# A change to a kernel

A Trainium2 kernel in raw Bass. Each change is traced through the code before it is run; then its result is given, and at the end why.

## The inputs

From the reference program:

~~~python
D_MODEL = 1024
BATCH = 1
SEQ = 256
DEPTH = 2
HEAD_DIM = 64
ROPE_THETA = 10000.0
RET_HEADS = 4
RET_DK = 64
RET_DV = 64
RET_CHUNK = 128
SWA_Q_HEADS = 6
SWA_KV_HEADS = 2
SWA_WINDOW = 128
SWA_BLOCK = 128
MLA_HEADS = 6
MLA_Q_RANK = 384
MLA_KV_RANK = 256
MLA_NOPE = 64
MLA_ROPE = 32
MLA_V = 64
MLA_BLOCK = 128
RET_W = RET_HEADS * RET_DV
SWA_W = SWA_Q_HEADS * HEAD_DIM
MLA_W = MLA_HEADS * MLA_V
D_MIX = RET_W + SWA_W + MLA_W
IN_SIZES = (
    RET_HEADS * RET_DK,
    RET_HEADS * RET_DK,
    RET_W,
    RET_W,
    SWA_Q_HEADS * HEAD_DIM,
    SWA_KV_HEADS * HEAD_DIM,
    SWA_KV_HEADS * HEAD_DIM,
    MLA_Q_RANK,
    MLA_KV_RANK,
    MLA_ROPE,
)
IN_COLS = sum(IN_SIZES)
N_EXPERTS = 16
N_GROUPS = 4
EXPERTS_PER_GROUP = N_EXPERTS // N_GROUPS
TOP_K = 2
D_EXPERT = 256
DEEPNORM_ALPHA = (2 * DEPTH) ** 0.25
DEEPNORM_BETA = (8 * DEPTH) ** -0.25
LN_EPS = 1e-5
RMS_EPS = 1e-6
NEG_INF = -1e30
N_HEADS = 8
N_KV_HEADS = 2
GQA_GROUP = N_HEADS // N_KV_HEADS
def setup_inputs(seed=0):
    out = dict(first_inputs(seed))
    for name, value in second_inputs(seed + 1).items():
        if name != "x":
            out[name + "_2"] = value
    return out
def setup_inputs(seed=0):
    import zlib
    import numpy as np
    out = dict(_drawn_inputs(seed))
    spreads = {}
    factors = {'ret_gn_w': 8.0,
     'swa_sinks': 8.0,
     'mla_q_norm_w': 5.607,
     'mla_kv_norm_w': 5.541,
     'b_gate_2': 8.0,
     'attn_sink_2': 23.925}
    for name, (base, spread) in spreads.items():
        noise = np.random.default_rng([zlib.crc32(name.encode()), seed]).standard_normal(out[name].shape)
        drawn = base * np.exp(spread * noise) if base else spread * noise
        out[name] = __import__('jax').numpy.asarray(drawn.astype(out[name].dtype))
    for name, factor in factors.items():
        out[name] = (out[name] * factor).astype(out[name].dtype)
    return out
~~~

## The kernel

This version passes the check below. Parts that the changes do not touch are left out, as marked.

~~~python
import numpy as np
import concourse.bass as bass
from concourse import mybir
from contextlib import ExitStack
F32 = mybir.dt.float32
F32R = mybir.dt.float32r
I32 = mybir.dt.int32
ACT = mybir.ActivationFunctionType
ALU = mybir.AluOpType
AX = mybir.AxisListType
P = 128
T = 256
NC = T // P
D = 1024
DK = D // P
DEPTH = 2
ALPHA = (2 * DEPTH) ** 0.25
# ... lines 18 to 25 left out
NE, FE = 16, 256
# ... lines 27 to 32 left out
RING = 3
# ... lines 34 to 39 left out
PAIRS = NE // 2
CAP = P // 2
MOE = 6 * PAIRS
# ... lines 43 to 46 left out
def moe_uses(slot):
    return len(range(slot, MOE, MOE_RING))
# ... lines 49 to 54 left out
BASE2 = DEPTH * S1
assert S1 % RING == 0 and S2 % RING == 0
CONST = {}
def _constants():
# ... lines 59 to 77 left out
    put("before", np.where(i < j, 1, 0))
    put("ones", np.ones((P, P)))
    put("slot", np.broadcast_to(np.arange(CAP) + 1, (P, CAP)))
# ... lines 81 to 113 left out
def job_table(jobs):
    at, count, release = {}, {}, []
    for n, (name, signal) in enumerate(jobs):
        at.setdefault(name, n)
        count[signal] = count.get(signal, 0) + 1
        release.append((signal, count[signal]))
# ... lines 120 to 125 left out
    def __init__(self, sem, per_layer, first=0):
        self.sem, self.per_layer, self.first = sem, per_layer, first
    def after(self, l, n):
        return l * self.per_layer + (n + self.first)
def program(nc, a, out):
    ctx = ExitStack()
    with ctx:
# ... lines 133 to 150 left out
        rows_of = sb("rows_of", [35 * DEPTH, P])
        cols = sb("cols", [P, 35 * DEPTH])
        cur1 = sb("cur1", [P, 7])
        cur2 = sb("cur2", [P, 28])
        sinks = sb("sinks", [P, DEPTH, SWH])
        sinks2 = sb("sinks2", [P, DEPTH, AH])
# ... lines 157 to 160 left out
        rw = sb("rw", [P, DK * NE + 16])
        small = sb("small", [P, 512])
        overflow = sb("overflow", [P, 1], I32)
        with ExitStack() as turn:
            proj = turn.enter_context(nc.sbuf_tensor("sb_proj", [P, NC, IN2], F32))
            arena = turn.enter_context(nc.sbuf_tensor("sb_arena", [P, 11584], F32))
            op_hi = turn.enter_context(nc.sbuf_tensor("sb_op_hi", [P, DK, T], F32R))
            op_lo = turn.enter_context(nc.sbuf_tensor("sb_op_lo", [P, DK, T], F32R))
        unit_work = sb("unit_work", [P, 2 * NC * FE])
        xT = sb("xT", [P, DK, T])
        xs_hi, xs_lo = sb("xs_hi", [P, NC, DK, P], F32R), sb("xs_lo", [P, NC, DK, P], F32R)
        in_slot = sb("in_slot", [P, NC, NE, CAP], F32R)
        y_hi, y_lo = sb("y_hi", [P, 2, D], F32R), sb("y_lo", [P, 2, D], F32R)
        xg = sb("xg", [P, 2, DK, 8 * CAP])
        of_slot = [lat_hi[:, p, :] if p < 5 else lat_lo[:, p - 5, :] for p in range(PAIRS)]
# ... lines 176 to 206 left out
        by_k = lambda t: t.rearrange("p (q k) -> p k q", k=DK)
# ... lines 208 to 238 left out
        hot = take(32).rearrange("p (c e) -> p c e", c=NC)
# ... lines 240 to 242 left out
        most = take(1)
        ss2, rms2, ss_raw1, ss_raw2 = take(2), take(2), take(4), take(2)
        rden = take(16)
        slot_gates = take(PAIRS)
        bank = [ctx.enter_context(nc.psum_tensor(f"bank{i}", [P, 512], F32)) for i in range(8)]
# ... lines 248 to 250 left out
            return bank[2 * ch + n]
        def gather_bank(k):
            return bank[(5, 6, 7, 4, 5, 6, 7, 5)[k]]
        def late_bank(k):
            return bank[(6, 7)[k] if k < 2 else 5]
        x_loaded, ident_in, block2_in = signal("x_loaded"), signal("ident_in"), signal("block2_in")
        cols_in, small_in, zero_set, set_up = signal("cols_in"), signal("small_in"), signal("zero_set"), signal("set_up")
        stored = signal("stored")
        raw_in = [[signal(f"raw_in{i}_{half}") for half in range(2)] for i in range(RING)]
        hi_made, lo_made, slab_done = signal("hi_made"), signal("lo_made"), signal("slab_done")
        moe_in = [signal(f"moe_in{i}", 16 * moe_uses(i)) for i in range(MOE_RING)]
        F = {}
        for name, n, first in (
            ("x_ready", 2, 2), ("cols", 1, 0), ("cur", 1, 0), ("opT", 8, 0), ("op_hi", 4, 0), ("op_lo", 4, 0),
            ("blk_c0", 5, 0), ("proj", 10, 0), ("ss_raw", 4, 0), ("ssq", 1, 0), ("rstd", 1, 0), ("latT", 3, 0),
            ("lat_hi", 3, 0), ("lat_lo", 3, 0), ("mla_q", 4, 0), ("mla_kv", 8, 0),
            ("sk2", 1, 0), ("mla_rot", 1, 0), ("ret_rot", 1, 0),
            ("job", len(JOBS1), 0), ("copied", 23, 0), ("masked", 12, 0), ("weighted", 4, 0),
            ("mix_hi", 5, 0), ("mix_lo", 5, 0), ("ret_out", 1, 0), ("negm", 4, 0), ("exped", 4, 0),
# ... lines 270 to 276 stand in the diff
            ("y_hi", 2 * PAIRS, 0), ("y_lo", 2 * PAIRS, 0), ("y", 4, 0),
        ):
            F[name] = signal("f_" + name, n, first)
        G = {}
        for name, n, first in (
            ("x_ready", 6, 2), ("cur", 1, 0), ("opT", 16, 0), ("op_hi", 16, 0), ("op_lo", 16, 0),
            ("ss", 3, 0), ("rstd", 3, 0), ("q_c0", 7, 0), ("proj", 6, 0), ("gate_in", 8, 0),
            ("gate", 4, 0), ("k_rot", 1, 0), ("rot", 1, 0), ("job", len(JOBS2), 0), ("copied", 13, 0),
            ("masked", 8, 0), ("mix_hi", 4, 0), ("mix_lo", 4, 0), ("negm", 2, 0), ("exped", 2, 0),
            ("probs", 2, 0), ("br_c0", 2, 0), ("z", 4, 0), ("out_c0", 1, 0),
            ("bgate", 16, 0), ("poolw", 16, 0), ("ss_raw", 6, 0),
            ("h_c0", 2 * NU2, 0), ("sg", 4 * NU2, 0), ("a", 4 * NU2, 0),
            ("aT", 2 * NU2, 0), ("a_hi", 2 * NU2, 0), ("a_lo", 2 * NU2, 0), ("y_c0", 2, 0),
        ):
            G[name] = signal("g_" + name, n, first)
        final_ss, final_rstd, final_out = signal("final_ss"), signal("final_rstd"), signal("final_out")
        def slab_number(base, per_layer, l, j):
            return l * per_layer + (j + base)
        def halves(buffers, first, second):
            return [[t[:, o:o + n] for t in buffers] for o, n in ((0, first), (HALF, second))]
        def split_hi(act, raw_count, number, slot, first=HALF, second=HALF):
            for i, (r, h) in enumerate(halves((raw[slot], whi[slot]), first, second)):
                if i == 0:
                    act.wait_ge(slab_done.sem, number + 1)
                act.wait_ge(raw_in[slot][i].sem, raw_count)
                nc.scalar.activation(h, r, ACT.Copy).then_inc(hi_made.sem, 1)
        def split_lo(dve, number, slot, first=HALF, second=HALF):
            for i, (r, h, o) in enumerate(halves((raw[slot], whi[slot], wlo[slot]), first, second)):
                dve.wait_ge(hi_made.sem, number * 2 + (i + 1))
                nc.vector.tensor_tensor(o, r, h.bitcast(F32), ALU.subtract).then_inc(lo_made.sem, 1)
        def products(ps, hi, lo, wh, wl, first, last):
            nc.tensor.matmul(ps, hi, wh, start=first, stop=False)
            nc.tensor.matmul(ps, hi, wl, start=False, stop=False)
            return nc.tensor.matmul(ps, lo, wh, start=False, stop=last)
        def moe_done(engine, l, s, layers_ago=0):
            done = F["done_b" if s % 2 else "done_a"]
            engine.wait_ge(done.sem, done.after(l, s // 2 + 1 - layers_ago * (MOE // 2)))
        def last_use(slot):
            return slot + MOE_RING * (moe_uses(slot) - 1)
# ... lines 316 to 324 left out
        def _(sp):
            sp.dma_start(ident, a["constants"][:, 0:P]).then_inc(ident_in.sem, 16)
            sp.dma_start(x[:], a["x"].rearrange("b (c p) d -> p (b c) d", p=P)).then_inc(x_loaded.sem, 16)
            def load(number, slot, pieces, at_once=False):
                if at_once:
                    sp.wait_ge(lo_made.sem, number * 2 + 2)
                for i in (1, 0) if at_once else (0, 1):
# ... lines 332 to 334 left out
                    sp.dma_start(dst, src).then_inc(raw_in[slot][i].sem, 16)
            def half_of(slot, half, nk, n):
                return raw[slot][:, HALF * half:HALF * half + nk * n].rearrange("p (k n) -> p k n", n=n)
            def rows(w, l, r0, nk, c0, n, slot):
                s = w[bass.ds(l, 1), r0:r0 + nk * P, c0:c0 + n].rearrange("l (k p) n -> p (l k) n", p=P)
                h = (nk + 1) // 2
                return [(half_of(slot, 0, h, n), s[:, 0:h, :]), (half_of(slot, 1, nk - h, n), s[:, h:nk, :])]
            with sp.Fori(0, DEPTH) as l:
# ... lines 343 to 362 left out
                def expert_slab(s, free):
# ... lines 364 to 366 left out
                    if s == MOE - 2 or s == MOE - 1:
                        p, n = PAIRS, 4 + s % 2
                    dst = moe[s % MOE_RING][:, :]
                    if n < 4:
                        e, h = 2 * p + n % 2, n // 2
                        w = a["exp_w_gate_up"][bass.ds(l, 1), e:e + 1, :, :].rearrange("l e (p k) n -> p (l e k) n", k=DK)[:, 4 * h:4 * h + 4, :]
# ... lines 373 to 391 left out
            def ffn(l, j0, w1, w3, w2):
                def up(number, j, u):
                    for h in range(2):
                        slot = (j + h) % RING
                        if j == 0:
                            moe_done(sp, DEPTH, last_use(raw_slot + h), 1)
                        load(number + h, slot, [
                            (half_of(slot, i, 4, FE),
                             w[bass.ds(l, 1), 512 * h:512 * h + 512, bass.ds(u * FE, FE)].rearrange("l (k p) n -> p (l k) n", p=P))
                            for i, w in enumerate((w1, w3))])
                def down(number, j, u):
                    slot = j % RING
                    v = raw[slot][:, :].rearrange("p (k n) -> p k n", n=D)
                    s = w2[bass.ds(l, 1), bass.ds(u * FE, FE), :].rearrange("l (k p) n -> p (l k) n", p=P)
                    load(number, slot, [(v[:, i:i + 1, :], s[:, i:i + 1, :]) for i in range(2)])
                up(slab_number(BASE2, S2, l, j0), j0, 0)
                with sp.Fori(1, NU2) as u:
                    if j0 == 0:
                        moe_done(sp, DEPTH, last_use(raw_slot + 2), 1)
# ... lines 411 to 415 left out
            with sp.Fori(0, DEPTH) as l:
# ... lines 417 to 436 left out
            for i in range(2):
                sp.wait_ge(lo_made.sem, 2 * (BASE2 + DEPTH * S2 + i) + 2)
                for half in range(2):
                    sp.sem_inc(raw_in[i][half].sem, 16)
# ... lines 441 to 446 left out
        def _(pool):
            nc.gpsimd.memset(half[:], -0.5)
            nc.gpsimd.memset(zero[:].bitcast(F32), 0.0).then_inc(zero_set.sem, 1)
            pool.sem_inc(lo_made.sem, 2 * RING)
            pool.sem_inc(slab_done.sem, RING)
            pool.sem_inc(F["done_a"].sem, MOE // 2)
            pool.sem_inc(F["done_b"].sem, MOE // 2)
            nc.gpsimd.memset(rw[:, DK * NE:], 0.0)
            small_loads = (
                (const[:, P:COMMON], a["constants"][:, P:COMMON]),
                (sinks[:].rearrange("p l h -> p (l h)"), a["swa_sinks"].rearrange("(o l) h -> o (l h)", o=1).to_broadcast([P, DEPTH * SWH])),
                (sinks2[:].rearrange("p l h -> p (l h)"), a["attn_sink_2"].rearrange("(o l) h -> o (l h)", o=1).to_broadcast([P, DEPTH * AH])),
                (rbias[:], a["router_bias"].rearrange("(o n) -> o n", o=1).to_broadcast([P, 16])),
                (per_block[:], a["constants"][:, COMMON:COMMON + PER_BLOCK]),
                (rw[:, 0:DK * NE], a["router_w"].rearrange("(p k) n -> p (k n)", k=DK)),
            )
            pool.wait_ge(x_loaded.sem, 16)
            pool.sem_inc(F["x_ready"].sem, 2)
            r = 0
            for name, n in VECTORS1 + VECTORS2:
                pool.dma_start(rows_of[r:r + DEPTH * n, :], a[name].rearrange("l (k p) -> (l k) p", p=P)).then_inc(cols_in.sem, 16)
                r += DEPTH * n
# ... lines 469 to 471 left out
            pool.sem_inc(set_up.sem, 1)
            def rotate(x1, x2, cos, sin, t1, t2):
# ... lines 474 to 476 left out
                pool.drain()
                tt(x1, x1, cos, ALU.mult)
                tt(x2, x2, cos, ALU.mult)
                pool.drain()
                tt(x1, x1, t2, ALU.subtract)
                tt(x2, x2, t1, ALU.add)
                pool.drain()
            def heads(view, h, d, tab, n):
                return view.rearrange("p (h d) -> p h d", d=d)
            with pool.Fori(0, DEPTH) as l:
# ... lines 487 to 493 left out
                pool.drain()
                pool.sem_inc(F["sk2"].sem, 1)
# ... lines 496 to 507 left out
                pool.drain()
                pool.sem_inc(F["mla_rot"].sem, 1)
# ... lines 510 to 516 left out
                pool.sem_inc(F["ret_rot"].sem, 1)
# ... lines 518 to 522 left out
            for ch in range(NC):
                pool.wait_ge(F["x_ready"].sem, F["x_ready"].after(DEPTH, ch + 1 - NC))
                pool.sem_inc(G["x_ready"].sem, 1)
            pool.dma_start(per_block[:], a["constants"][:, COMMON + PER_BLOCK:]).then_inc(small_in.sem, 16)
            pool.wait_ge(small_in.sem, 16 * (1 + len(small_loads)))
            pool.sem_inc(set_up.sem, 1)
# ... lines 529 to 531 left out
            with pool.Fori(0, DEPTH) as l:
# ... lines 533 to 544 left out
                pool.drain()
                pool.sem_inc(G["rot"].sem, 1)
# ... lines 547 to 550 left out
        def _(pe):
            pe.wait_ge(zero_set.sem, 1)
            pe.wait_ge(ident_in.sem, 16)
            def wait(S, name, l, n):
                pe.wait_ge(S[name].sem, S[name].after(l, n))
            def slab_ready(number):
                pe.wait_ge(lo_made.sem, number * 2 + 2 * (1 + RING))
            def tile(slot, n, half, k, c0, width):
                o = (k * n if k < half else HALF + (k - half) * n) + c0
                return whi[slot][:, o:o + width], wlo[slot][:, o:o + width]
            def tile_pair(slot, k):
                return (t[slot][:, :].rearrange("p (i k n) -> p i k n", i=2, n=FE)[:, :, k, :] for t in (whi, wlo))
            def slab(number, slot, n, tiles, dst, opening, closing, c0_signal=None, hi=op_hi, lo=op_lo, before=None, paired=False):
                slab_ready(number)
                for ch in range(NC):
                    for k, t in enumerate(tiles):
                        if before is not None:
                            before(ch, t)
                        tok = slice(ch * P, ch * P + P)
                        w = tile_pair(slot, k) if paired else tile(slot, n, (len(tiles) + 1) // 2, k, 0, n)
# ... lines 571 to 583 left out
            def halves_ready(S, l, n0):
                def before(ch, t):
                    if t % 4 == 0:
                        wait(S, "op_lo", l, n0 + 2 * ch + t // 4 + 1)
                return before
            def unit_up(number, slot, h_signal, before, paired):
                slab(number, slot, 512, range(0, 4), lambda ch: bank[HB + ch][:, :], True, False, before=before, paired=paired)
                slab(number + 1, (slot + 1) % RING, 512, range(4, 8), lambda ch: bank[HB + ch][:, :], False, True, h_signal, before=before, paired=paired)
            def unit_transposes(S, l, before, n):
# ... lines 593 to 597 left out
            def unit_down(S, l, number, slot, n, closing, c0_signal=None):
                pe.wait_ge(S["a_lo"].sem, S["a_lo"].after(l, n))
                slab_ready(number)
                for ch in range(NC):
                    for nh in range(2):
                        for k in range(2):
                            tok = slice(ch * P, ch * P + P)
                            i = products(ybank(ch, nh)[:, :], act_hi[:, k, tok], act_lo[:, k, tok],
                                         *tile(slot, D, 1, k, 512 * nh, 512), False, closing and k == 1)
# ... lines 607 to 616 left out
            def units(S, l, base, per_layer, j0, count, n0, y_c0, before=None, paired=True, opened=False):
                num = lambda j: slab_number(base, per_layer, l, j)
                unit_up(num(j0), j0 % RING, S["h_c0"], before, paired)
# ... lines 620 to 622 left out
                with pe.Fori(1, count) as u:
# ... lines 624 to 627 left out
                j = j0 + 3 * count - 1
                unit_down(S, l, num(j), j % RING, n0 + count, True, y_c0)
            class Jobs:
                def __init__(self, S, l, release):
                    self.S, self.l, self.release, self.n = S, l, release, 0
                def take(self):
                    n, self.n = self.n, self.n + 1
                    if n >= 4:
                        name, count = self.release[n - 4]
                        wait(self.S, name, self.l, count)
                    return bank[4 + n % 4]
                def done(self, i):
                    i.then_inc(self.S["job"].sem, 1)
            def transposed_tiles(jobs, tiles):
                for o in range(0, len(tiles), 2):
                    b = jobs.take()
                    for n, view in enumerate(tiles[o:o + 2]):
                        for ch in range(NC):
# ... lines 646 to 652 stand in the diff
                def block1(b, j, before=None, halves=range(2)):
                    n = BLOCKS1[b][1]
                    at = 2 * (b % 2)
                    for h in halves:
                        slab(num(j + h), (j + h) % RING, n, range(4 * h, 4 * h + 4), lambda ch: bank[at + ch][:, 0:n],
                             h == 0, h == 1, F["blk_c0"] if h else None, before=before)
                block1(0, 0, halves_ready(F, l, 0))
                block1(1, 2)
                pe.wait_ge(cols_in.sem, 16 * (len(VECTORS1) + len(VECTORS2)))
                n = 35 * DEPTH
                nc.tensor.transpose(bank[7][:, 0:n], rows_of[:, :], ident[0:n, 0:n]).then_inc(F["cols"].sem, 1)
                wait(F, "proj", l, 4)
                for t in range(5):
                    o = CQ + t * P
                    for ch in range(NC):
                        i = nc.tensor.transpose(bank[4 + t // 2][:, (t % 2) * T + ch * P:(t % 2) * T + ch * P + P], proj[:, ch, o:o + P], ident)
                    if t % 2 or t == 4:
                        i.then_inc(F["latT"].sem, 1)
# ... lines 671 to 768 left out
                open_residual(1)
                wait(F, "ro", l, 1)
                transposed_tiles(jobs, [lambda ch, t=t: ret_c[:, ch, t * P:t * P + P] for t in range(2)])
                wait(F, "copied", l, 23)
                head_outputs(3, lambda h, kc: proj[:, kc, MV + HD * h:MV + HD * h + HD],
                             lambda h, s: pt1[:, h % 2, s, h // 2, :], range(3))
                wait(F, "mix_lo", l, 3)
                for i in range(4):
                    if i == 2:
                        wait(F, "mix_lo", l, 5)
                    h, nh = i // 2, i % 2
                    slab(num(S1_OUT + i), (S1_OUT + i) % RING, 512, range(4 * h, 4 * h + 4), lambda ch: ybank(ch, nh)[:, :],
                         False, h == 1, F["mix_c0"] if i == 3 else None)
                def routing_transposes(ch):
                    wait(F, "ln1", l, ch + 1)
                    for h in range(2):
                        for k in range(4):
                            i = nc.tensor.transpose(bank[4 + 2 * ch + h][:, k * P:k * P + P], by_k(x[:, ch, :])[:, 4 * h + k, :], ident)
# ... lines 787 to 792 stand in the diff
                            i.then_inc(F["logit"].sem, 1)
                def fold(ch):
# ... lines 795 to 806 stand in the diff
                open_residual(1)
# ... lines 808 to 837 stand in the diff
                    return [moe[n % MOE_RING] for n in (s, s + 1)]
                streams = (slice(0, CAP), slice(CAP, P))
                done = ("done_a", "done_b")
                def pair_up(p):
                    if p:
                        wait(F, "aT_out", l, p)
                    if p == 4:
                        wait(F, "xg_d", l, 12)
                    for h in range(2):
                        w = expert_slabs(up_slab(p, h))
                        for k in range(4):
                            if p == 0:
                                wait(F, "xg_d" if k % 2 else "xg_a", l, 2 * h + k // 2 + 1)
                                if h == 0 and k == 0:
                                    wait(F, "xg_d", l, 2)
                            for e, r in enumerate(streams):
                                o = CAP * ((2 * p + e) % 8)
                                i = nc.tensor.matmul(bank[4][r, :], xg[:, p // 4, 4 * h + k, o:o + CAP], w[e][:, 512 * k:512 * k + 512],
# ... lines 856 to 858 left out
                def pair_slots(p):
                    to = [in_slot[:, ch, 2 * p:2 * p + 2, :].rearrange("p e n -> p (e n)").bitcast(F32) for ch in range(NC)]
                    if p == 0:
                        wait(F, "gates", l, 1)
                        wait(F, "in_slot", l, 4)
                    elif p <= 4:
                        wait(F, "xg_d", l, 4 + 2 * p)
# ... lines 866 to 869 left out
                    i.then_inc(F["slot"].sem, 1)
                def late_gather(k):
                    if k >= 2:
                        if k % 2:
                            wait(F, "xg_d", l, 4 + k)
                        else:
                            wait(F, "of_slot", l, k // 2 + 1)
                    for ch in range(NC):
                        i = gather(1, k, late_bank(k), ch)
                    i.then_inc(F["gathered"].sem, 1)
# ... lines 880 to 884 left out
                def pair_down(p):
# ... lines 886 to 888 left out
                    else:
                        wait(F, "xg_d", l, 6)
                    wait(F, "aT_out", l, p + 1)
                    for nh in range(2):
                        for f in range(2):
                            for e, r in enumerate(streams):
                                o = D * f + 512 * nh
                                i = nc.tensor.matmul(bank[6 + nh][r, :], pair_aT[:, p % 2, f, CAP * e:CAP * e + CAP], w[e][:, o:o + 512], start=f == 0, stop=f == 1)
                                if f == 1:
                                    i.then_inc(F[done[e] if nh else ("y0_a", "y0_b")[e]].sem, 1)
                def scatter(p):
                    for nh in range(2):
                        wait(F, "y_lo", l, 2 * p + nh + 1)
                        cols = slice(512 * nh, 512 * nh + 512)
                        for ch in range(NC):
                            to = of_slot[p][:, ch * P:ch * P + P]
                            nc.tensor.matmul(ybank(ch, nh)[:, :], to, y_hi[:, p % 2, cols], start=False, stop=False)
                            i = nc.tensor.matmul(ybank(ch, nh)[:, :], to, y_lo[:, p % 2, cols], start=False, stop=p == PAIRS - 1)
                            if p == PAIRS - 1:
                                i.then_inc(F["y"].sem, 1)
                def all_up(p):
                    if p:
                        wait(F, "aT_out", l, p)
                    for h in range(2):
                        w = expert_slabs(up_slab(p, h))
                        for e in range(2):
                            for ch in range(NC):
                                for k in range(4):
                                    i = nc.tensor.matmul(bank[4 + 2 * e + ch][:, :], xT[:, 4 * h + k, ch * P:ch * P + P], w[e][:, 512 * k:512 * k + 512],
                                                         start=h == 0 and k == 0, stop=h == 1 and k == 3)
                            i.then_inc(F[done[e]].sem, 1)
                def all_turn(p):
                    wait(F, "a", l, p + 1)
                    for e in range(2):
                        for f in range(2):
                            for ch in range(NC):
                                i = nc.tensor.transpose(bank[4 + e][:, f * T + ch * P:f * T + ch * P + P], all_a[:, e, ch, f * P:f * P + P], ident)
                    i.then_inc(F["aT"].sem, 1)
                def all_down(p):
                    w = expert_slabs(down_slab(p))
                    wait(F, "aT_out", l, p + 1)
                    for e in range(2):
                        for ch in range(NC):
                            for nh in range(2):
                                for f in range(2):
                                    o = D * f + 512 * nh
# ... lines 935 to 956 stand in the diff
                        if p:
                            pair_down(p - 1)
                        if p < 4:
                            late_gather(2 * p)
                        pair_turn(p)
                        if p >= 2:
                            scatter(p - 2)
                        if p < 4:
                            late_gather(2 * p + 1)
# ... lines 966 to 971 stand in the diff
                def transposes_k(stage, banks=TPB):
                    for ch in range(NC):
                        wait(G, "x_ready", l, 2 * stage + ch + 1 - NC)
                        for n in range(4):
                            for k in range(2):
                                o = (2 * n + k) * P
                                i = nc.tensor.transpose(bank[banks + n][:, k * T + ch * P:k * T + ch * P + P], x[:, ch, o:o + P], ident)
                            if ch == NC - 1:
                                i.then_inc(G["opT"].sem, 1)
                def pairs_ready(n0):
                    def before(ch, t):
                        if ch == 0 and t % 2 == 0:
                            wait(G, "op_lo", l, n0 + t // 2 + 1)
                    return before
                transposes_k(0)
                units(G, l, BASE2, S2, 0, NU2, 0, G["y_c0"], pairs_ready(0))
                transposes_k(1)
                def block2(b, j, at, before=None):
                    for h in range(2):
                        slab(num(j + h), (j + h) % RING, 512, range(4 * h, 4 * h + 4), lambda ch: bank[at + ch][:, :],
                             h == 0, h == 1, G["q_c0"] if h else None, before=before)
# ... lines 993 to 1074 left out
                for i in range(4):
                    h, nh = i // 2, i % 2
                    slab(num(S2_OUT + i), (S2_OUT + i) % RING, 512, range(4 * h, 4 * h + 4), lambda ch: bank[4 + 2 * ch + nh][:, :],
                         h == 0, h == 1, G["out_c0"] if i == 3 else None, before=z_ready if nh == 0 else None)
# ... lines 1079 to 1081 left out
        def _(act):
            def wait(S, name, l, n):
                act.wait_ge(S[name].sem, S[name].after(l, n))
# ... lines 1085 to 1089 left out
            def units_hi(S, l, base, per_layer, j0, count, n0, col):
# ... lines 1091 to 1095 left out
                def silu(u, last_slab):
                    for ch in range(NC):
# ... lines 1098 to 1101 left out
                        nc.scalar.activation(sg[:, ch, :], bank[HB + ch][:, 0:FE], ACT.Silu,
# ... lines 1103 to 1113 left out
                with act.Fori(1, count - 1) as u:
# ... lines 1115 to 1117 left out
                unit(count - 1)
                hi_part(n0 + count)
                ahead(j0 + 3, count - 1)
                ahead(j0 + 4, count - 1)
# ... lines 1122 to 1128 left out
            with act.Fori(0, DEPTH) as l:
# ... lines 1130 to 1170 left out
                for n, (c0, w) in enumerate(((CQ, 384), (CKV, 256))):
                    for ch in range(NC):
                        act.drain()
# ... lines 1174 to 1214 left out
                hi1(l, 15)
                mix_hi(0, AT1["o_swa"], 2, 2)
                mix_hi(1, AT1["o_swa"] + 1, 4, 1)
                act.drain()
                nc.scalar.activation(proj[:, :, RG:RG + 256], proj[:, :, RG:RG + 256], ACT.Silu).then_inc(F["silu_g"].sem, 1)
                hi1(l, 16)
                copies([(pt1[:, g, s, :, :].rearrange("p h n -> p (h n)"), P, 384) for g in range(2) for s in range(3)], AT1["p_mla"], 17)
                mix_hi(2, AT1["T_ro"], 0, 2, cur1[:, 5:7])
                mix_hi(3, AT1["o_mla"], 5, 2)
                mix_hi(4, AT1["o_mla"] + 1, 7, 1)
                hi1(l, 17)
                def routing_out(n):
                    wait(F, "opT", l, 4 + n + 1)
                    ch, h = n // 2, n % 2
                    nc.scalar.activation(xT[:, 4 * h:4 * h + 4, ch * P:ch * P + P], bank[4 + n][:, :].rearrange("p (k t) -> p k t", k=4),
                                         ACT.Copy).then_inc(F["xT_a"].sem, 1)
                def logit_out(ch):
                    wait(F, "logit", l, 4 * ch + 4)
# ... lines 1233 to 1238 stand in the diff
                token_hi(0)
                routing_out(2)
                logit_out(1)
# ... lines 1242 to 1247 stand in the diff
                size = act.value_load(overflow[0:1, 0:1], min_val=0, max_val=T)
                def following(i):
                    moe_done(act, l, last_use(whi_slot + i))
                    hi1(l, S1 + i)
                def products_done(p):
                    moe_done(act, l, up_slab(p, 1))
                    moe_done(act, l, up_slab(p, 1) + 1)
                def down_hi(p):
                    for nh in range(2):
                        if nh == 0:
                            wait(F, "y0_a", l, p + 1)
                            wait(F, "y0_b", l, p + 1)
                        else:
                            moe_done(act, l, down_slab(p))
                            moe_done(act, l, down_slab(p) + 1)
                        nc.scalar.activation(y_hi[:, p % 2, 512 * nh:512 * nh + 512], bank[6 + nh][:, :], ACT.Copy).then_inc(F["y_hi"].sem, 1)
                with act.If(size > CAP):
                    for p in range(PAIRS):
                        products_done(p)
                        for e in range(2):
                            for ch in range(NC):
                                i = nc.scalar.activation(all_sg[:, e, ch, :], bank[4 + 2 * e + ch][:, 0:FE], ACT.Silu)
                        i.then_inc(F["sg"].sem, 1)
                    act.sem_inc(F["of_slot"].sem, PAIRS)
                    act.sem_inc(F["y_hi"].sem, 2 * PAIRS)
                    following(0)
                with act.Else():
                    for p in range(PAIRS):
                        products_done(p)
                        nc.scalar.activation(pair_sg, bank[4][:, 0:FE], ACT.Silu).then_inc(F["sg"].sem, 1)
                        wait(F, "slot", l, p + 1)
                        for e, r in enumerate((slice(0, CAP), slice(CAP, P))):
# ... lines 1280 to 1284 left out
                    down_hi(PAIRS - 1)
                following(1)
            with act.Fori(0, DEPTH) as l:
                def squares(stage):
                    for ch in range(NC):
                        act.drain()
# ... lines 1291 to 1306 left out
                moe_done(act, DEPTH, last_use(whi_slot + 2), 1)
# ... lines 1308 to 1334 left out
                def gate(b):
                    wait(G, "gate_in", l, 2 * b + 2)
                    o = GATES[b]
                    nc.scalar.activation(proj[:, :, o:o + 512], proj[:, :, o:o + 512], ACT.Sigmoid).then_inc(G["gate"].sem, 1)
# ... lines 1339 to 1388 left out
            for ch in range(NC):
                act.wait_ge(G["x_ready"].sem, G["x_ready"].after(DEPTH, 0))
                act.drain()
                nc.scalar.activation(proj[:, ch, GA:GA + D], x[:, ch, :], ACT.Square, accum_out=ss_raw2[:, ch:ch + 1]).then_inc(G["ss_raw"].sem, 1)
        @block.vector
        def _(dve):
            tt, ts, stt = nc.vector.tensor_tensor, nc.vector.tensor_scalar, nc.vector.scalar_tensor_tensor
            def wait(S, name, l, n):
                dve.wait_ge(S[name].sem, S[name].after(l, n))
# ... lines 1398 to 1403 left out
            def units_lo(S, l, base, per_layer, j0, count, n0, col):
# ... lines 1405 to 1422 left out
                with dve.Fori(1, count - 1) as u:
# ... lines 1424 to 1426 left out
                unit(count - 1)
                lo_part(n0 + count)
                return lambda j_fixed: ahead(j_fixed, count - 1)
# ... lines 1430 to 1435 left out
            def row_max(dst, src):
                nc.vector.tensor_reduce(dst, src, axis=AX.X, op=ALU.max, negate=True)
            def layer_columns(l, vectors, cur, row):
                at = 0
                for _, n in vectors:
                    nc.vector.tensor_copy(cur[:, at:at + n], cols[:, bass.ds(l * n + row, n)])
                    at, row = at + n, row + DEPTH * n
            lo1(0, 0)
            with dve.Fori(0, DEPTH) as l:
# ... lines 1445 to 1450 left out
                nc.vector.tensor_copy(cols[:], bank[7][:, 0:35 * DEPTH])
                dve.drain()
# ... lines 1453 to 1467 left out
                def masked(group, job, scale, masks):
# ... lines 1469 to 1475 left out
                    dve.drain()
                    o = 8 * b
                    row_max(negm[:, o:o + 3], s1[:, b, :, 0:P])
                    nc.vector.tensor_reduce(negm[:, o + 3:o + 6], s1[:, b, :, P:3 * P], axis=AX.X, op=ALU.max, negate=True) \
                        if group < 2 else \
                        nc.vector.tensor_reduce(negm[:, o + 3:o + 6], s1[:, b, :, P:3 * P], axis=AX.X, op=ALU.max, negate=True).then_inc(F["negm"].sem, 1)
                    if group < 2:
                        dve.drain()
# ... lines 1484 to 1486 left out
                        dve.drain()
                        tt(by(dsink[:, o:o + 6]), m, ns, ALU.subtract).then_inc(F["negm"].sem, 1)
                def probs(group):
# ... lines 1490 to 1492 left out
                    if group < 2:
                        tt(rsum[:, o:o + 6], rsum[:, o:o + 6], es[:, o:o + 6], ALU.add)
                        dve.drain()
                    nc.vector.reciprocal(rden[:, o:o + 6], rsum[:, o:o + 6])
                    dve.drain()
# ... lines 1498 to 1535 left out
                nc.vector.tensor_reduce(gn[:, 0:8], o, axis=AX.X, op=ALU.add)
                dve.drain()
                ts(gn[:, 0:8], gn[:, 0:8], 1.0 / HD, None, ALU.mult)
                dve.drain()
                tt(heads(rot1), o, by_head(0), ALU.subtract).then_inc(F["ret_out"].sem, 1)
                dve.drain()
                tt(rot2, rot1, rot1, ALU.mult)
                dve.drain()
                nc.vector.tensor_reduce(gn[:, 8:16], heads(rot2), axis=AX.X, op=ALU.add)
                dve.drain()
# ... lines 1546 to 1548 left out
                dve.drain()
# ... lines 1550 to 1556 left out
                def layer_norm(n0, there, done):
                    for ch in range(NC):
# ... lines 1559 to 1563 left out
                        dve.drain()
                        nc.vector.bn_aggr(mv[:, ch, :], stats[:, ch, :])
                        dve.drain()
# ... lines 1567 to 1571 left out
                        dve.drain()
# ... lines 1573 to 1581 left out
                def token_lo(ch):
                    wait(F, "xs_hi", l, ch + 1)
                    tt(xs_lo[:, ch, :, :], by_k(x[:, ch, :]), xs_hi[:, ch, :, :].bitcast(F32), ALU.subtract).then_inc(F["xs_lo"].sem, 1)
                wait(F, "opT", l, 8)
                nc.vector.tensor_copy(xT[:, 4:8, P:T], bank[7][:, :].rearrange("p (k t) -> p k t", k=4)).then_inc(F["xT_d"].sem, 1)
                token_lo(0)
                wait(F, "routed", l, 1)
                def step(i):
                    dve.drain()
                def ranks(v, groups, gt, diff, out):
                    n = [P, groups, 4, 4]
                    after = c("after4").rearrange("p (i j) -> p i j", i=4).unsqueeze(1).to_broadcast(n)
                    step(tt(gt, v.unsqueeze(2).to_broadcast(n), v.unsqueeze(3).to_broadcast(n), ALU.is_gt))
                    step(tt(gt, gt, after, ALU.mult))
                    step(tt(diff, gt, gt.rearrange("p g i j -> p g j i"), ALU.subtract))
                    step(nc.vector.tensor_reduce(out, diff, axis=AX.X, op=ALU.add))
                four = lambda name, groups: c(name).unsqueeze(1).to_broadcast([P, groups, 4])
                step(tt(biased, scores, rbias[:].unsqueeze(1).to_broadcast([P, NC, 16]), ALU.add))
                grouped = biased.rearrange("p c (g n) -> p (c g) n", g=4)
                ranks(grouped, 8, above, beats, order)
                step(tt(sel, order, four("two4", 8), ALU.is_lt))
                step(tt(best, grouped, sel, ALU.mult))
                step(nc.vector.tensor_reduce(gscore, best, axis=AX.X, op=ALU.add))
                by_chunk = lambda t: t.rearrange("p (c g) -> p c g", c=NC)
# ... lines 1606 to 1611 stand in the diff
                    n = [P, 8, CAP]
# ... lines 1613 to 1621 stand in the diff
                    wait(F, "gathered", l, k + 1)
                    nc.vector.tensor_copy(xg[:, 0, k, :], gather_bank(k)[:, :]).then_inc(F["xg_d"].sem, 1)
                step(tt(gates, scores, hot, ALU.mult))
                step(nc.vector.tensor_reduce(gsum, gates, axis=AX.X, op=ALU.add))
                step(nc.vector.reciprocal(grec, gsum))
                tt(gates, gates, grec.unsqueeze(2).to_broadcast([P, NC, 16]), ALU.mult).then_inc(F["gates"].sem, 1)
                slots(1, 0)
                slots(1, 1)
                dve.drain()
                size = dve.value_load(overflow[0:1, 0:1], min_val=0, max_val=T)
                def following():
                    moe_done(dve, l, last_use(wlo_slot))
                    lo1(l, S1)
                def late_out(k):
                    wait(F, "gathered", l, DK + k + 1)
                    nc.vector.tensor_copy(xg[:, 1, k, :], late_bank(k)[:, :]).then_inc(F["xg_d"].sem, 1)
                def down_lo(p):
                    for nh in range(2):
# ... lines 1640 to 1644 left out
                with dve.If(size > CAP):
                    for p in range(PAIRS):
# ... lines 1647 to 1655 left out
                    dve.sem_inc(F["y_lo"].sem, 2 * PAIRS)
                    dve.sem_inc(F["xg_d"].sem, DK)
                    following()
                with dve.Else():
                    for p in range(PAIRS):
# ... lines 1661 to 1672 left out
                    down_lo(PAIRS - 1)
                layer_norm(2, lambda ch, nh: wait(F, "y", l, (1, 3)[nh] if ch == 0 else 4), "x_ready")
            with dve.Fori(0, DEPTH) as l:
                layer_columns(l, VECTORS2, cur2, 7 * DEPTH)
# ... lines 1677 to 1702 left out
                moe_done(dve, DEPTH, last_use(wlo_slot + 1), 1)
                lo2(l, 1)
                mean_squares(0)
                moe_done(dve, DEPTH, last_use(wlo_slot + 2), 1)
# ... lines 1707 to 1724 left out
                def masked(g):
# ... lines 1726 to 1730 left out
                    dve.drain()
# ... lines 1732 to 1734 left out
                    dve.drain()
# ... lines 1736 to 1738 left out
                    dve.drain()
                    tt(by(dsink[:, o:o + 8]), m, ns, ALU.subtract).then_inc(G["negm"].sem, 1)
                def probs(g):
# ... lines 1742 to 1744 left out
                    dve.drain()
                    nc.vector.reciprocal(rden[:, o:o + 8], rsum[:, o:o + 8])
                    dve.drain()
# ... lines 1748 to 1796 left out
                for nh in range(2):
                    gated(1, nh)
                    dve.drain()
# ... lines 1800 to 1822 left out
            dve.wait_ge(G["ss_raw"].sem, G["ss_raw"].after(DEPTH, 2))
# ... lines 1824 to 1846 left out
~~~

## The check

Each version is built for the chip and then run in the instruction-level simulator with its race detector on. The run must end, and the outputs must be finite and agree with the reference within bounds. A version can fail by a data race, a semaphore race, a deadlock, NaN or inf, wrong values, a read of memory that it has not written, or a refusal by the build. The simulator fills memory that was never written with NaN and refuses most reads of bytes that still belong to an earlier tile. The race detector takes semaphore waits and drains, with what follows from them, as order. Queue order serves between TensorE's matmuls and transposes, except in the row-tile case below; on another engine it does not order a compute instruction's write after an earlier compute instruction's read, whatever the distance. It also counts as data races, when nothing orders them, two engines on one PSUM bank and 32-partition quadrant, reads included; two matmuls from different row tiles of one tiling mode into one bank and quadrant; and two Pool instructions in which different Q7 cores both read or both write the same 16 partitions, the cores being counted from each operand's start partition. A wait on an engine's compute instruction covers its earlier compute instructions. Most reads of SBUF or PSUM bytes last written under another tensor's name are refused, padding included.

## Change 1, to the kernel above

~~~diff
--- before.py
+++ after.py
@@ -270,7 +270,7 @@
             ("probs", 4, 0), ("silu_g", 1, 0), ("ret_var", 1, 0), ("ret_rstd", 1, 0), ("ro", 1, 0),
             ("mix_c0", 1, 0), ("ln_var", 4, 0), ("ln_rstd", 4, 0), ("ln1", 2, 0), ("table", 64, 0),
             ("xT_a", 3, 0), ("xT_d", 1, 0), ("logit", 8, 0), ("logit_out", 2, 0), ("folded", 2, 0), ("routed", 1, 0),
-            ("hot", 1, 0), ("ranked", 1, 0), ("sized", 1, 0), ("in_slot", 4, 0), ("xs_hi", 2, 0), ("xs_lo", 2, 0),
+            ("hot", 1, 0), ("counted", 1, 0), ("ranked", 1, 0), ("sized", 1, 0), ("in_slot", 4, 0), ("xs_hi", 2, 0), ("xs_lo", 2, 0),
             ("gathered", 2 * DK, 0), ("xg_a", 4, 0), ("xg_d", 12, 0), ("gates", 1, 0), ("slot", PAIRS, 0), ("of_slot", PAIRS, 0),
             ("sg", PAIRS, 0), ("a", PAIRS, 0), ("aT", PAIRS, 0), ("aT_out", PAIRS, 0),
             ("done_a", MOE // 2, MOE // 2), ("done_b", MOE // 2, MOE // 2), ("y0_a", PAIRS, 0), ("y0_b", PAIRS, 0),
@@ -646,7 +646,7 @@
                             v = view(ch)
                             i = nc.tensor.transpose(b[0:v.shape[1], n * T + ch * P:n * T + ch * P + P], v, ident)
                     jobs.done(i)
-            with pe.Fori(0, DEPTH) as l:
+            for l in range(DEPTH):
                 jobs = Jobs(F, l, RELEASE1)
                 num = lambda j: slab_number(0, S1, l, j)
                 transposes_c(F, lambda ch, o: x[:, ch, o:o + P], lambda ch: wait(F, "x_ready", l, ch + 1 - 2))
@@ -787,6 +787,8 @@
                         i.then_inc(F["opT"].sem, 1)
                 def router(ch):
                     for k in range(DK):
+                        if k % 4 == 0:
+                            wait(F, *((("xT_a", l, 1), ("xT_a", l, 2)), (("xT_a", l, 3), ("xT_d", l, 1)))[ch][k // 4])
                         r = slice(32 * (k % 4), 32 * (k % 4) + 32)
                         i = nc.tensor.matmul(bank[4 + 2 * ch][r, 0:P], rw[:, NE * k:NE * k + 32], xT[:, k, ch * P:ch * P + P], start=k < 4, stop=k >= 4)
                         if k >= 4:
@@ -795,12 +797,9 @@
                     wait(F, "logit_out", l, ch + 1)
                     nc.tensor.matmul(bank[5][:, NE * ch:NE * ch + NE], logits_t[:, ch, :], c("fold"), start=True, stop=True).then_inc(F["folded"].sem, 1)
                 routing_transposes(0)
-                wait(F, "xT_a", l, 2)
                 router(0)
                 routing_transposes(1)
                 fold(0)
-                wait(F, "xT_a", l, 3)
-                wait(F, "xT_d", l, 1)
                 router(1)
                 fold(1)
                 open_residual(0)
@@ -808,30 +807,31 @@
                 wait(F, "hot", l, 1)
                 b = bank[4]
                 before, ones = c("before"), c("ones")
+                def count(n, last):
+                    nc.tensor.matmul(b[:, n * NE:n * NE + NE], ones, hot[:, 0, :], start=True, stop=False)
+                    return nc.tensor.matmul(b[:, n * NE:n * NE + NE], last, hot[:, 1, :], start=False, stop=True)
+                count(2, ones).then_inc(F["counted"].sem, 1)
                 nc.tensor.matmul(b[:, 0:NE], before, hot[:, 0, :], start=True, stop=True)
-                for n, last in ((1, before), (2, ones)):
-                    nc.tensor.matmul(b[:, n * NE:n * NE + NE], ones, hot[:, 0, :], start=True, stop=False)
-                    i = nc.tensor.matmul(b[:, n * NE:n * NE + NE], last, hot[:, 1, :], start=False, stop=True)
-                i.then_inc(F["ranked"].sem, 1)
+                count(1, before).then_inc(F["ranked"].sem, 1)
+                wait(F, "sized", l, 1)
+                size = pe.value_load(overflow[0:1, 0:1], min_val=0, max_val=T)
                 def gather(half, k, b, ch):
                     to = in_slot[:, ch, 8 * half:8 * half + 8, :].rearrange("p e n -> p (e n)")
                     nc.tensor.matmul(b[:, :], xs_hi[:, ch, k, :], to, start=ch == 0, stop=False)
                     return nc.tensor.matmul(b[:, :], xs_lo[:, ch, k, :], to, start=False, stop=ch == 1)
-                wait(F, "xs_lo", l, 1)
-                wait(F, "in_slot", l, 1)
-                for k in range(4):
-                    if k == 3:
-                        wait(F, "sized", l, 1)
-                    gather(0, k, gather_bank(k), 0)
-                wait(F, "xs_lo", l, 2)
-                wait(F, "in_slot", l, 2)
-                for k in range(4):
-                    gather(0, k, gather_bank(k), 1).then_inc(F["gathered"].sem, 1)
-                for k, (name, n) in zip(range(4, DK), (("xg_a", 1), ("xg_d", 1), ("xg_a", 2), ("xg_a", 3))):
-                    wait(F, name, l, n)
-                    gather(0, k, gather_bank(k), 0)
-                    gather(0, k, gather_bank(k), 1).then_inc(F["gathered"].sem, 1)
-                size = pe.value_load(overflow[0:1, 0:1], min_val=0, max_val=T)
+                def early_gather():
+                    wait(F, "xs_lo", l, 1)
+                    wait(F, "in_slot", l, 1)
+                    for k in range(4):
+                        gather(0, k, gather_bank(k), 0)
+                    wait(F, "xs_lo", l, 2)
+                    wait(F, "in_slot", l, 2)
+                    for k in range(4):
+                        gather(0, k, gather_bank(k), 1).then_inc(F["gathered"].sem, 1)
+                    for k, (name, n) in zip(range(4, DK), (("xg_a", 1), ("xg_d", 1), ("xg_a", 2), ("xg_a", 3))):
+                        wait(F, name, l, n)
+                        gather(0, k, gather_bank(k), 0)
+                        gather(0, k, gather_bank(k), 1).then_inc(F["gathered"].sem, 1)
                 def expert_slabs(s):
                     for n in (s, s + 1):
                         pe.wait_ge(moe_in[n % MOE_RING].sem, moe_in[n % MOE_RING].after(l, 16 * (n // MOE_RING + 1)))
@@ -935,22 +935,8 @@
                                     i = nc.tensor.matmul(ybank(ch, nh)[:, :], all_aT[:, p % 2, e, f * T + ch * P:f * T + ch * P + P], w[e][:, o:o + 512],
                                                          start=False, stop=p == PAIRS - 1 and e == 1 and f == 1)
                         i.then_inc(F[done[e]].sem, 1)
-                with pe.If(size > CAP):
-                    wait(F, "xg_a", l, 4)
-                    wait(F, "xg_d", l, 4)
-                    for p in range(PAIRS):
-                        all_up(p)
-                        if p:
-                            all_down(p - 1)
-                        all_turn(p)
-                    all_down(PAIRS - 1)
-                    pe.drain()
-                    pe.sem_inc(F["y"].sem, 4)
-                    pe.sem_inc(F["gathered"].sem, DK)
-                    pe.sem_inc(F["slot"].sem, PAIRS)
-                    pe.sem_inc(F["y0_a"].sem, PAIRS)
-                    pe.sem_inc(F["y0_b"].sem, PAIRS)
-                with pe.Else():
+                with pe.If(size <= CAP):
+                    early_gather()
                     for p in range(PAIRS):
                         pair_up(p)
                         pair_slots(p)
@@ -966,6 +952,22 @@
                     pair_down(PAIRS - 1)
                     scatter(PAIRS - 2)
                     scatter(PAIRS - 1)
+                with pe.Else():
+                    early_gather()
+                    wait(F, "xg_a", l, 4)
+                    wait(F, "xg_d", l, 4)
+                    for p in range(PAIRS):
+                        all_up(p)
+                        if p:
+                            all_down(p - 1)
+                        all_turn(p)
+                    all_down(PAIRS - 1)
+                    pe.drain()
+                    pe.sem_inc(F["y"].sem, 4)
+                    pe.sem_inc(F["gathered"].sem, DK)
+                    pe.sem_inc(F["slot"].sem, PAIRS)
+                    pe.sem_inc(F["y0_a"].sem, PAIRS)
+                    pe.sem_inc(F["y0_b"].sem, PAIRS)
             with pe.Fori(0, DEPTH) as l:
                 jobs = Jobs(G, l, RELEASE2)
                 num = lambda j: slab_number(BASE2, S2, l, j)
@@ -1233,6 +1235,7 @@
                     nc.scalar.activation(logits_t[:, ch, :], bank[4 + 2 * ch][:, 0:P], ACT.Copy).then_inc(F["logit_out"].sem, 1)
                 def token_hi(ch):
                     nc.scalar.activation(xs_hi[:, ch, :, :], by_k(x[:, ch, :]), ACT.Copy).then_inc(F["xs_hi"].sem, 1)
+                nc.scalar.preload_act_table(ACT.Sigmoid)
                 routing_out(0)
                 routing_out(1)
                 logit_out(0)
@@ -1242,6 +1245,7 @@
                 wait(F, "folded", l, 2)
                 nc.scalar.activation(scores.rearrange("p c e -> p (c e)"), bank[5][:, 0:32], ACT.Sigmoid).then_inc(F["routed"].sem, 1)
                 token_hi(1)
+                nc.scalar.preload_act_table(ACT.Silu)
                 for k in range(0, DK, 2):
                     wait(F, "gathered", l, k + 1)
                     nc.scalar.activation(xg[:, 0, k, :], gather_bank(k)[:, :], ACT.Copy).then_inc(F["xg_a"].sem, 1)
@@ -1606,6 +1610,10 @@
                 ranks(by_chunk(gscore), NC, above[:, 0:NC, :, :], beats[:, 0:NC, :, :], order[:, 0:NC, :])
                 step(tt(by_chunk(ghot), order[:, 0:NC, :], four("one4", NC), ALU.is_lt))
                 tt(hot.rearrange("p c (g n) -> p (c g) n", g=4), sel, ghot.unsqueeze(2).to_broadcast([P, 8, 4]), ALU.mult).then_inc(F["hot"].sem, 1)
+                wait(F, "counted", l, 1)
+                step(nc.vector.tensor_reduce(most, bank[4][:, 2 * NE:3 * NE], axis=AX.X, op=ALU.max))
+                step(nc.vector.tensor_copy(overflow[:], most))
+                dve.sem_inc(F["sized"].sem, 1)
                 wait(F, "ranked", l, 1)
                 step(stt(out=slot_of, in0=bank[4][:, 0:2 * NE].rearrange("p (c e) -> p c e", c=NC), scalar=1.0, in1=hot, op0=ALU.add, op1=ALU.mult))
                 def slots(half, ch):
@@ -1613,9 +1621,6 @@
                     tt(in_slot[:, ch, 8 * half:8 * half + 8, :], c("slot").unsqueeze(1).to_broadcast(n),
                        slot_of[:, ch, 8 * half:8 * half + 8].unsqueeze(2).to_broadcast(n), ALU.is_equal).then_inc(F["in_slot"].sem, 1)
                 slots(0, 0)
-                step(nc.vector.tensor_reduce(most, bank[4][:, 2 * NE:3 * NE], axis=AX.X, op=ALU.max))
-                step(nc.vector.tensor_copy(overflow[:], most))
-                dve.sem_inc(F["sized"].sem, 1)
                 token_lo(1)
                 slots(0, 1)
                 for k in range(1, DK, 2):
~~~

### Trace

1. The hunks in order.
   - Signal table: new semaphore `counted`, one per layer.
   - PE loop: `with pe.Fori(0, DEPTH) as l` becomes `for l in range(DEPTH)`, so `l` is a plain integer, 0 then 1.
   - `router`: waits on `xT_a` and `xT_d` move inside, one per half of `k`. They guard xT and banks 4 and 6.
   - Before the calls `router(0)` and `router(1)`: the three old waits are removed.
   - Counting: the totals (bank 4, columns 32:48) are computed first and signal `counted`. Columns 0:16 and 16:32 follow and signal `ranked`. The `sized` wait and `value_load` of `overflow` move ahead of the gathers, which become `early_gather()`.
   - The branches: the condition turns to `size <= CAP`, the bodies swap, and each begins with `early_gather()`.
   - ACT: two `preload_act_table` calls, Sigmoid and Silu.
   - DVE: the reduce of bank 4 into `most`, the copy into `overflow` and the `sized` increment move from after `slots(0, 0)` to before the `ranked` wait, behind a new wait on `counted`.

2. The semaphore and the unrolled loop. `after(l, n)` is `l * self.per_layer + (n + self.first)`. For `counted` it gives 1 in layer 0 and 2 in layer 1. PE increments it once per layer through `count(2, ones).then_inc(F["counted"].sem, 1)`, and DVE waits once. With integer `l` the same formula serves every other wait, and `slab_number` is integer arithmetic too. Some PE lines between are left out (671 to 768, for instance), so any use of `l` there is not visible. Nothing printed in the PE body needs a register.

3. The router waits. Can a matmul read xT or overwrite a bank too early?
   - ch 0, k 0: waits `xT_a` 1, posted by `routing_out(0)`, which copies bank 4 to xT k 0..3. The matmul writes bank 4, already read.
   - ch 0, k 4: waits `xT_a` 2, posted by `routing_out(1)`, bank 5 to k 4..7.
   - ch 1, k 0: waits `xT_a` 3, from `routing_out(2)`, bank 6. The target is `bank[4 + 2 * ch]`, bank 6.
   - ch 1, k 4: waits `xT_d` 1, from the DVE copy of bank 7 to `xT[:, 4:8, P:T]`.
   `fold(0)` writes bank 5 after the whole of `router(0)`, hence after `xT_a` 2. The tuple indexed by `[ch][k // 4]` unpacks into `name, l, n`, matching `wait(S, name, l, n)`. Each tile of xT and each bank is released before use, so this hunk holds.

4. The accumulation bits in bank 4. `count(2, ones)` opens with `start=True` and adds with `start=False`. Then `before` with `start=True` clears the bits of the whole bank, but not the data in columns 32:48. `count(1, before)` opens and closes its own pair with no opening in between. The Trainium skill's PSUM page says `first_mm` clears bits, not data, so all three results are numerically right. Column 32:48 is the total, and 16:32 is the rank of chunk 1.

5. Who touches bank 4 during the reduce? The PE order is:
   - `count(2, ones).then_inc(F["counted"].sem, 1)`
   - `nc.tensor.matmul(b[:, 0:NE], before, hot[:, 0, :], start=True, stop=True)`
   - `count(1, before).then_inc(F["ranked"].sem, 1)`
   - `wait(F, "sized", l, 1)`
   with `b = bank[4]` and all 128 output partitions. The DVE order is:
   - `wait(F, "counted", l, 1)`
   - `step(nc.vector.tensor_reduce(most, bank[4][:, 2 * NE:3 * NE], ...))`
   - the copy to `overflow`, then `dve.sem_inc(F["sized"].sem, 1)`
   - `wait(F, "ranked", l, 1)`

   Is there an edge from the reduce to the later matmuls? PE's first wait after `counted` is on `sized`, and it stands after the three remaining matmuls. Is there an edge from those matmuls to the reduce? DVE's wait on `ranked` stands after the reduce. So the `before` matmul and both matmuls of `count(1, before)` are unordered with the reduce in both directions.

   The columns differ: 32:48 is read, 0:32 is written. That does not help. All three ranges lie in the one 2 KiB bank and all four quadrants. The PSUM page states that a TensorE write and a VectorE read in one bank and quadrant collide at any address, without arbitration, and the check counts that as a data race. In the old order the reduce came after the `ranked` wait, which covered every matmul on bank 4. The new order removes that cover. It happens in layer 0, whatever the token counts.

6. Could something else between the two engines order it? After `hot`, PE takes no DVE signal until `sized`. DVE takes none from PE after `counted` until `ranked`. `step` only drains DVE itself. The finding stands.

7. The remaining uses of bank 4. `gather_bank(3)` is bank 4 and is written by `early_gather`. Must it follow the `stt` that reads columns 0:32? `early_gather` waits `in_slot` 1, which `slots(0, 0)` posts after `step(stt(...))` has drained, so the read is over. The reduce is over too, through `sized`. The later k 4 to 7 waits on `xg_a` and `xg_d` are carried over unchanged.

8. `overflow` and the branches. PE loads `overflow` after `sized`, which follows the copy and its drain, so the bytes are written under that name. ACT loads it after consuming `gathered`, which only comes after PE passed `sized`. DVE writes and reads it on its own queue with `dve.drain()` between. PE's `size <= CAP` and the others' `size > CAP` split the same values in the same way. Both PE bodies run `early_gather` once, giving 8 increments of `gathered`. The overflow body adds `DK` more, and the other body's `late_gather` gives 8 through k 0..7. ACT and DVE need `gathered` before their own branch, and PE posts it without needing theirs: no cycle.

9. The ACT preloads touch no kernel tensor in the printed lines. The first precedes `routing_out(0)` and the second follows the Sigmoid. Copies stand between, and the ScalarE page says copy is in every set, so neither preload can leave Copy without its table. The Trainium skill does not say more of this call.

10. Weighing. The waits, counts, branches and values hold. The one fault is the DVE reduce of bank 4 columns 32:48 beside the unsynchronised PE matmuls to columns 0:32 of the same bank and quadrants, met in the first layer. No edge exists on any schedule, so the detector is expected to report a PSUM bank conflict before anything else goes wrong.

Verdict before the run: it fails with a data race (chance of passing: 4 in 100).

### Result

The version failed with a data race.

~~~text
PsumBankConflict: PSUM bank conflict (core 0): DVE READ(bank4) and the earlier PE WRITE(bank4) both use PSUM bank 4, partitions 0-31, and nothing orders them: the earlier instruction is PE instruction #632 and engine DVE is only synchronized with PE instructions through #629.
Prior Instruction I-2364 :  PE Matmult out=[dt.float32@bank4_set+16:[[512, 128], [1, 16]]] in=[dt.float32@sb_small_set+320:[[512, 128], [1, 16]], dt.float32@sb_const_set+768:[[1352, 128], [1, 128]]] start_tensor_calc=False stop_tensor_calc=True tile_size=(128, 128) tile_position=(0, 0)  update:S[f_ranked]++1
Current Instruction I-8623 : DVE TensorReduce wait:S[f_counted]>=R[DVE_tmp_8202] out=[dt.float32@sb_small_set+404:[[512, 128], [1, 1]]] in=[dt.float32@bank4_set+32:[[512, 128], [1, 16]]] op=AluOpType.max axis=AxisListType.X 
~~~

## Trying a fix

Step 5 found this: after `counted` DVE knows PE only through #629, while #632, which posts `f_ranked`, still writes bank 4. The totals need a bank without concurrent writes. Bank 5 serves: `hot` follows the Sigmoid read, and its next gather follows `sized`. A `ranked` wait would undo the early size.

~~~diff
--- before.py
+++ after.py
@@ -808,10 +808,10 @@
                 b = bank[4]
                 before, ones = c("before"), c("ones")
-                def count(n, last):
-                    nc.tensor.matmul(b[:, n * NE:n * NE + NE], ones, hot[:, 0, :], start=True, stop=False)
-                    return nc.tensor.matmul(b[:, n * NE:n * NE + NE], last, hot[:, 1, :], start=False, stop=True)
-                count(2, ones).then_inc(F["counted"].sem, 1)
+                def count(to, n, last):
+                    nc.tensor.matmul(to[:, n * NE:n * NE + NE], ones, hot[:, 0, :], start=True, stop=False)
+                    return nc.tensor.matmul(to[:, n * NE:n * NE + NE], last, hot[:, 1, :], start=False, stop=True)
+                count(bank[5], 2, ones).then_inc(F["counted"].sem, 1)
                 nc.tensor.matmul(b[:, 0:NE], before, hot[:, 0, :], start=True, stop=True)
-                count(1, before).then_inc(F["ranked"].sem, 1)
+                count(b, 1, before).then_inc(F["ranked"].sem, 1)
                 wait(F, "sized", l, 1)
                 size = pe.value_load(overflow[0:1, 0:1], min_val=0, max_val=T)
@@ -1612,5 +1612,5 @@
                 tt(hot.rearrange("p c (g n) -> p (c g) n", g=4), sel, ghot.unsqueeze(2).to_broadcast([P, 8, 4]), ALU.mult).then_inc(F["hot"].sem, 1)
                 wait(F, "counted", l, 1)
-                step(nc.vector.tensor_reduce(most, bank[4][:, 2 * NE:3 * NE], axis=AX.X, op=ALU.max))
+                step(nc.vector.tensor_reduce(most, bank[5][:, 2 * NE:3 * NE], axis=AX.X, op=ALU.max))
                 step(nc.vector.tensor_copy(overflow[:], most))
                 dve.sem_inc(F["sized"].sem, 1)
~~~

The reduce now reads bank 5 while the three rank matmuls write bank 4. Bank 5 was last read by the Sigmoid, ordered through `routed` and `hot`; its next printed write, `gather_bank(0)`, stands after `sized`. Semaphore counts and space stay the same. The remaining risk is an unprinted use of bank 5, or a fault of the unrolled loop or the preloads that the early stop hid, which seems small. Chance of passing: 88 in 100.

The patched version passed the check.

The run confirms the move to bank 5; it does not test each hunk alone, and the patched version was not run on a chip. The patch cures the fault, adds no order and gives up nothing. One phrase is too strong: "would undo the early size". With a `ranked` wait the reduce would still precede the `stt`, and `sized` the gathers; only the overlap with three matmuls would go.

## Why change 1 failed

The rule that decides the case is in the check and the Trainium skill's PSUM page: two engines may not use one bank and 32-partition quadrant unordered, whatever the columns. Before the change the reduce stood after the `ranked` wait, which covered every matmul of the group.

A chip would be harmed if the accesses overlapped: that page measured `PSUM_COLLISION` and wrong read data. Here that could corrupt `overflow` (not run).

The trace in hindsight. The forecast was right. Step 5 decided it: it named the missing edge both ways, and the message confirms it. Step 2 rested partly on left-out PE lines, and said so. The patched version passes with the unrolled loop, the split router waits, the exchanged branches and the two `preload_act_table` calls all in it, so under this check none of them is a fault, and neither is a use of `l` in the left-out PE lines. It also keeps the early `sized`.

To carry over. When a signal is moved earlier so that another engine can use a PSUM bank sooner, list every access to the same quadrants of that bank that the signalling engine issues after the signal, and find an edge for each; disjoint columns of one bank and quadrant are no protection.
